# Reordering of the second feature unit's work on ACT, Pool and DVE in the final prompt feed-forward pass, with the last two sample stores moved earlier

A Trainium2 kernel in raw Bass, reviewed for correctness before it was run.

## The reference

~~~python
import math
import jax, jax.numpy as jnp
from jax import lax
import numpy as np
D_MODEL = 1024
BATCH = 1
SEQ = 1024
DEPTH = 1
DEC_BATCH = 1
DEC_SEQ = 512
PAST_LEN = 128
HEAD_DIM = 64
DIFF_HEADS = 4
DIFF_QK_DIM = HEAD_DIM
DIFF_V_DIM = 2 * HEAD_DIM
GQA_HEADS = 8
GQA_KV_HEADS = 2
GQA_GROUP = GQA_HEADS // GQA_KV_HEADS
DIFF_WIDTH = DIFF_HEADS * DIFF_V_DIM
GQA_WIDTH = GQA_HEADS * HEAD_DIM
MIX_WIDTH = DIFF_WIDTH + GQA_WIDTH
COL_SIZES = (DIFF_HEADS * 2 * DIFF_QK_DIM,
             DIFF_HEADS * 2 * DIFF_QK_DIM,
             DIFF_HEADS * DIFF_V_DIM,
             GQA_HEADS * HEAD_DIM,
             GQA_KV_HEADS * HEAD_DIM,
             GQA_KV_HEADS * HEAD_DIM)
IN_COLS = sum(COL_SIZES)
SPLITS = [int(v) for v in np.cumsum(COL_SIZES)[:-1]]
ROPE_THETA = 500000.0
PARTIAL_ROPE_DIM = HEAD_DIM // 4
AXIAL_THETA = 10000.0
GRID_W = 64
Q_BLOCK = 128
N_MEM = 256
XATTN_HEADS = 4
XATTN_HEAD_DIM = D_MODEL // XATTN_HEADS
D_FF = 2816
CONV_WIDTH = 3
EPS = 1e-6
kernel_name = "hybrid_diff_gqa2d_memxattn_convffn_encoder"
def _rmsnorm(x, g):
    x32 = x.astype(jnp.float32)
    y = x32 * lax.rsqrt(jnp.mean(x32 * x32, axis=-1, keepdims=True) + EPS)
    return (y * g.astype(jnp.float32)).astype(x.dtype)
def _rope_cos_sin(pos, dim, theta):
    inv = theta ** (-jnp.arange(0, dim, 2, dtype=jnp.float32) / dim)
    ang = pos.astype(jnp.float32)[:, None] * inv[None, :]
    return jnp.cos(ang), jnp.sin(ang)
def _rotate(x, cos, sin):
    half = x.shape[-1] // 2
    x1 = x[..., :half].astype(jnp.float32)
    x2 = x[..., half:].astype(jnp.float32)
    return jnp.concatenate([x1 * cos - x2 * sin, x1 * sin + x2 * cos], axis=-1).astype(x.dtype)
def _partial_rope(x, cos, sin):
    return jnp.concatenate([_rotate(x[..., :PARTIAL_ROPE_DIM], cos, sin), x[..., PARTIAL_ROPE_DIM:]], axis=-1)
def _axial_rope(x, cos_r, sin_r, cos_c, sin_c):
    h = HEAD_DIM // 2
    return jnp.concatenate([_rotate(x[..., :h], cos_r, sin_r), _rotate(x[..., h:], cos_c, sin_c)], axis=-1)
def _sweep_query_blocks(fn, q):
    S = q.shape[-2]
    nblk = S // Q_BLOCK
    qb = jnp.moveaxis(q.reshape(q.shape[:-2] + (nblk, Q_BLOCK, q.shape[-1])), -3, 0)
    out = lax.map(fn, qb)
    out = jnp.moveaxis(out, 0, -3)
    return out.reshape(out.shape[:-3] + (S, out.shape[-1]))
def _diff_attention(q, k, v, lam):
    scale = DIFF_QK_DIM ** -0.5
    kf = k.astype(jnp.float32)
    def block(qb):
        s = jnp.einsum('bhmqd,bhmkd->bhmqk', qb.astype(jnp.float32), kf) * scale
        p = jax.nn.softmax(s, axis=-1)
        a = p[:, :, 0] - lam * p[:, :, 1]
        return jnp.einsum('bhqk,bhkd->bhqd', a.astype(v.dtype), v)
    return _sweep_query_blocks(block, q)
def _gqa_attention(q, k, v):
    scale = HEAD_DIM ** -0.5
    kf = k.astype(jnp.float32)
    def block(qb):
        s = jnp.einsum('bkgqd,bksd->bkgqs', qb.astype(jnp.float32), kf) * scale
        p = jax.nn.softmax(s, axis=-1)
        return jnp.einsum('bkgqs,bksd->bkgqd', p.astype(v.dtype), v)
    return _sweep_query_blocks(block, q)
def _encoder_layer(x, mem, rope_tabs, layer_idx, norm_mix_g, w_in, lambda_q1, lambda_k1, lambda_q2, lambda_k2,
                   diff_subln_g, gqa_q_norm_g, gqa_k_norm_g, w_out, norm_xattn_g, norm_mem_g, w_xq, w_xkv, w_xo,
                   norm_ffn_g, w_up, conv_w, conv_b, w_down):
    B, S, _ = x.shape
    cos_p, sin_p, cos_r, sin_r, cos_c, sin_c = rope_tabs
    h = _rmsnorm(x, norm_mix_g)
    proj = jnp.einsum('bsd,de->bse', h, w_in)
    dq, dk, dv, gq, gk, gv = jnp.split(proj, SPLITS, axis=-1)
    dq = _partial_rope(dq.reshape(B, S, DIFF_HEADS, 2, DIFF_QK_DIM).transpose(0, 2, 3, 1, 4), cos_p, sin_p)
    dk = _partial_rope(dk.reshape(B, S, DIFF_HEADS, 2, DIFF_QK_DIM).transpose(0, 2, 3, 1, 4), cos_p, sin_p)
    dv = dv.reshape(B, S, DIFF_HEADS, DIFF_V_DIM).transpose(0, 2, 1, 3)
    lambda_init = 0.8 - 0.6 * math.exp(-0.3 * layer_idx)
    lam = (jnp.exp(jnp.sum(lambda_q1.astype(jnp.float32) * lambda_k1.astype(jnp.float32)))
           - jnp.exp(jnp.sum(lambda_q2.astype(jnp.float32) * lambda_k2.astype(jnp.float32)))
           + lambda_init)
    d_out = _diff_attention(dq, dk, dv, lam)
    d_out = _rmsnorm(d_out, diff_subln_g) * (1.0 - lambda_init)
    d_out = d_out.transpose(0, 2, 1, 3).reshape(B, S, DIFF_WIDTH)
    gq = _rmsnorm(gq.reshape(B, S, GQA_HEADS, HEAD_DIM), gqa_q_norm_g)
    gq = gq.reshape(B, S, GQA_KV_HEADS, GQA_GROUP, HEAD_DIM).transpose(0, 2, 3, 1, 4)
    gq = _axial_rope(gq, cos_r, sin_r, cos_c, sin_c)
    gk = _rmsnorm(gk.reshape(B, S, GQA_KV_HEADS, HEAD_DIM), gqa_k_norm_g).transpose(0, 2, 1, 3)
    gk = _axial_rope(gk, cos_r, sin_r, cos_c, sin_c)
    gv = gv.reshape(B, S, GQA_KV_HEADS, HEAD_DIM).transpose(0, 2, 1, 3)
    g_out = _gqa_attention(gq, gk, gv)
    g_out = g_out.transpose(0, 3, 1, 2, 4).reshape(B, S, GQA_WIDTH)
    x = x + jnp.einsum('bse,ed->bsd', jnp.concatenate([d_out, g_out], axis=-1), w_out)
    h = _rmsnorm(x, norm_xattn_g)
    m = _rmsnorm(mem, norm_mem_g)
    n_mem = mem.shape[1]
    q = jnp.einsum('bsd,de->bse', h, w_xq).reshape(B, S, XATTN_HEADS, XATTN_HEAD_DIM)
    kv = jnp.einsum('bmd,de->bme', m, w_xkv).reshape(B, n_mem, 2, XATTN_HEADS, XATTN_HEAD_DIM)
    mk, mv = kv[:, :, 0], kv[:, :, 1]
    s = jnp.einsum('bshd,bmhd->bhsm', q.astype(jnp.float32), mk.astype(jnp.float32)) * (XATTN_HEAD_DIM ** -0.5)
    p = jax.nn.softmax(s, axis=-1)
    o = jnp.einsum('bhsm,bmhd->bshd', p.astype(mv.dtype), mv).reshape(B, S, D_MODEL)
    x = x + jnp.einsum('bsd,de->bse', o, w_xo)
    h = _rmsnorm(x, norm_ffn_g)
    u = jnp.einsum('bsd,df->bsf', h, w_up)
    up = jnp.pad(u, ((0, 0), (1, 1), (0, 0)))
    u = up[:, :-2] * conv_w[0] + up[:, 1:-1] * conv_w[1] + up[:, 2:] * conv_w[2] + conv_b
    a, b = jnp.split(u, 2, axis=-1)
    x = x + jnp.einsum('bsf,fd->bsd', jax.nn.silu(a) * b, w_down)
    return x
def _run_trunk(x, mem, norm_mix_g, w_in, lambda_q1, lambda_k1, lambda_q2, lambda_k2, diff_subln_g,
               gqa_q_norm_g, gqa_k_norm_g, w_out, norm_xattn_g, norm_mem_g, w_xq, w_xkv, w_xo,
               norm_ffn_g, w_up, conv_w, conv_b, w_down, final_norm_g):
    S = x.shape[1]
    rows = S // GRID_W
    pos = jnp.arange(S, dtype=jnp.int32)
    row_idx = jnp.repeat(jnp.arange(rows, dtype=jnp.int32), GRID_W)
    col_idx = jnp.tile(jnp.arange(GRID_W, dtype=jnp.int32), rows)
    cos_p, sin_p = _rope_cos_sin(pos, PARTIAL_ROPE_DIM, ROPE_THETA)
    cos_r, sin_r = _rope_cos_sin(row_idx, HEAD_DIM // 2, AXIAL_THETA)
    cos_c, sin_c = _rope_cos_sin(col_idx, HEAD_DIM // 2, AXIAL_THETA)
    tabs = (cos_p, sin_p, cos_r, sin_r, cos_c, sin_c)
    for l in range(DEPTH):
        x = _encoder_layer(x, mem, tabs, l, norm_mix_g[l], w_in[l], lambda_q1[l], lambda_k1[l], lambda_q2[l],
                           lambda_k2[l], diff_subln_g[l], gqa_q_norm_g[l], gqa_k_norm_g[l], w_out[l],
                           norm_xattn_g[l], norm_mem_g[l], w_xq[l], w_xkv[l], w_xo[l], norm_ffn_g[l],
                           w_up[l], conv_w[l], conv_b[l], w_down[l])
    return _rmsnorm(x, final_norm_g)
def setup_inputs(seed: int = 0) -> dict:
    key = jax.random.key(seed)
    ks = jax.random.split(key, 26)
    f32 = jnp.float32
    def nrm(k, shape, scale):
        return jax.random.normal(k, shape, f32) * scale
    def gain(k, shape):
        return 1.0 + 0.02 * jax.random.normal(k, shape, f32)
    L = DEPTH
    return {
        "x_prompt": nrm(ks[0], (BATCH, SEQ, D_MODEL), 1.0),
        "x_sample": nrm(ks[1], (DEC_BATCH, DEC_SEQ, D_MODEL), 1.0),
        "mem_prompt": nrm(ks[2], (BATCH, N_MEM, D_MODEL), 1.0),
        "mem_sample": nrm(ks[3], (DEC_BATCH, N_MEM, D_MODEL), 1.0),
        "norm_mix_g": gain(ks[4], (L, D_MODEL)),
        "w_in": nrm(ks[5], (L, D_MODEL, IN_COLS), D_MODEL ** -0.5),
        "lambda_q1": nrm(ks[6], (L, DIFF_QK_DIM), 0.1),
        "lambda_k1": nrm(ks[7], (L, DIFF_QK_DIM), 0.1),
        "lambda_q2": nrm(ks[8], (L, DIFF_QK_DIM), 0.1),
        "lambda_k2": nrm(ks[9], (L, DIFF_QK_DIM), 0.1),
        "diff_subln_g": gain(ks[10], (L, DIFF_V_DIM)),
        "gqa_q_norm_g": gain(ks[11], (L, HEAD_DIM)),
        "gqa_k_norm_g": gain(ks[12], (L, HEAD_DIM)),
        "w_out": nrm(ks[13], (L, MIX_WIDTH, D_MODEL), MIX_WIDTH ** -0.5),
        "norm_xattn_g": gain(ks[14], (L, D_MODEL)),
        "norm_mem_g": gain(ks[15], (L, D_MODEL)),
        "w_xq": nrm(ks[16], (L, D_MODEL, D_MODEL), D_MODEL ** -0.5),
        "w_xkv": nrm(ks[17], (L, D_MODEL, 2 * D_MODEL), D_MODEL ** -0.5),
        "w_xo": nrm(ks[18], (L, D_MODEL, D_MODEL), D_MODEL ** -0.5),
        "norm_ffn_g": gain(ks[19], (L, D_MODEL)),
        "w_up": nrm(ks[20], (L, D_MODEL, 2 * D_FF), D_MODEL ** -0.5),
        "conv_w": nrm(ks[21], (L, CONV_WIDTH, 2 * D_FF), 0.5),
        "conv_b": nrm(ks[22], (L, 2 * D_FF), 0.02),
        "w_down": nrm(ks[23], (L, D_FF, D_MODEL), D_FF ** -0.5),
        "final_norm_g": gain(ks[24], (D_MODEL,)),
    }
def reference(x_prompt, x_sample, mem_prompt, mem_sample, norm_mix_g, w_in, lambda_q1, lambda_k1, lambda_q2,
              lambda_k2, diff_subln_g, gqa_q_norm_g, gqa_k_norm_g, w_out, norm_xattn_g, norm_mem_g, w_xq, w_xkv,
              w_xo, norm_ffn_g, w_up, conv_w, conv_b, w_down, final_norm_g):
    y_prompt = _run_trunk(x_prompt, mem_prompt, norm_mix_g, w_in, lambda_q1, lambda_k1, lambda_q2, lambda_k2,
                          diff_subln_g, gqa_q_norm_g, gqa_k_norm_g, w_out, norm_xattn_g, norm_mem_g, w_xq, w_xkv,
                          w_xo, norm_ffn_g, w_up, conv_w, conv_b, w_down, final_norm_g)
    y_sample = _run_trunk(x_sample, mem_sample, norm_mix_g, w_in, lambda_q1, lambda_k1, lambda_q2, lambda_k2,
                          diff_subln_g, gqa_q_norm_g, gqa_k_norm_g, w_out, norm_xattn_g, norm_mem_g, w_xq, w_xkv,
                          w_xo, norm_ffn_g, w_up, conv_w, conv_b, w_down, final_norm_g)
    return (y_prompt, y_sample)
_drawn_inputs = setup_inputs
def setup_inputs(seed=0):
    import zlib
    import numpy as np
    out = dict(_drawn_inputs(seed))
    spreads = {}
    factors = {'norm_mix_g': 2.926,
     'lambda_q1': 3.896,
     'lambda_k2': 8.0,
     'diff_subln_g': 4.718,
     'gqa_q_norm_g': 8.0,
     'gqa_k_norm_g': 8.0,
     'norm_xattn_g': 8.0,
     'norm_mem_g': 8.0,
     'norm_ffn_g': 5.308,
     'conv_b': 4.883,
     'final_norm_g': 2.858}
    for name, (base, spread) in spreads.items():
        noise = np.random.default_rng([zlib.crc32(name.encode()), seed]).standard_normal(out[name].shape)
        drawn = base * np.exp(spread * noise) if base else spread * noise
        out[name] = __import__('jax').numpy.asarray(drawn.astype(out[name].dtype))
    for name, factor in factors.items():
        out[name] = (out[name] * factor).astype(out[name].dtype)
    return out
~~~

## The kernel before

This version passed the check below.

Parts that the change does not touch are left out, as marked.

~~~python
import itertools
import math
from collections import deque, namedtuple
from contextlib import ExitStack
import numpy as np
import concourse.bass as bass
from concourse import mybir
F32 = mybir.dt.float32
F32R = mybir.dt.float32r
ALU = mybir.AluOpType
ACT = mybir.ActivationFunctionType
AX = mybir.AxisListType
P = 128
D = 1024
KT = D // P
SEQS = (1024, 512)
TOK = sum(SEQS)
NT = TOK // P
SEGS = [(0, 1024), (1024, 512)]
N_MEM = 256
MEM_TOK = 2 * N_MEM
MT = MEM_TOK // P
HD = 64
DIFF_HEADS = 4
GQA_HEADS = 8
GQA_GROUPS = 2
X_HEADS = 4
X_HD = D // X_HEADS
D_FF = 2816
FT = D_FF // P
BANK = 512
GRID_W = 64
EPS = 1e-6
LAMBDA_INIT = 0.8 - 0.6 * 1.0
QK_SCALE = HD ** -0.5
X_SCALE = X_HD ** -0.5
DQ0, DK0, DV0 = 0, 512, 1024
GQ0, GK0, GV0 = 1536, 2048, 2176
UNIT = 384
# ... lines 40 to 42 left out
def make_constants(nc, ctx, block):
    ident = ctx.enter_context(nc.sbuf_tensor("ident", [P, P], F32))
    half = ctx.enter_context(nc.sbuf_tensor("minus_half", [P, 8], F32))
    made = ctx.enter_context(nc.semaphore("constants_made"))
# ... lines 47 to 55 left out
UNITS = [("diff", n) for n in range(DIFF_HEADS)] + [("gqa", n) for n in range(GQA_GROUPS)]
NU = len(UNITS)
PT = SEQS[0] // P
HSLOTS, PSLOTS, COLS = 3, 6, 16
NAT = 5 * P
RAWS = 3
PARTS = 4 * X_HEADS
EARLY, FIRST_ACC = 4, 6
HEAD_ORDER = [("mem_load", 0), ("xkv_load", 0), ("mem_load", 1), ("mem_load", 2), ("xkv_load", 1), ("mem_load", 3)]
HEAD_LOADS = {step: (n - len(HEAD_ORDER)) * 1e5 for n, step in enumerate(HEAD_ORDER)}
# ... lines 66 to 85 left out
HOP = {"PE": 0.4, "DVE": 0.08, "ACT": 0.08, "POOL": 0.1}
OVERLAP = {"PE": 0.0, "DVE": 0.08, "ACT": 0.1, "POOL": 0.03}
RING = {"turn": "lo", "qk_turn": "qk_lo", "sumsq": "sub_mean", "spread": "finish"}
PATIENCE = {"PE": 0.0, "DVE": 0.009321, "ACT": 0.270238, "POOL": 1.00686, "SP": 0.0}
SHIFT = {
# ... lines 91 to 178 left out
def plan(pairs, bounds):
# ... lines 180 to 223 left out
    for i in range(NU * NT):
# ... lines 225 to 249 left out
        put("ACT", done + 0.1, 0.65 if diff else 0.9, "nat", (i,), ("proj", (i, 3)), ("rstd", (MT + t,)),
            *([("qk_turn", (i - 2,)), ("v_split", (i - 2,))] if i >= 2 else []))
        late = [("key_out", (X_HEADS - 1, 1)), ("value_store", (X_HEADS - 1, 3)), ("value_store", (X_HEADS - 1, 2))] if i == NT else []
        put("POOL", done + (2.2 if diff else 0.8), 0.85 if diff else 0.6, "v_split", (i,), ("nat", (i,)), *late)
        if diff:
            put("POOL", done + 0.7, 1.5, "rope", (i,), ("nat", (i,)))
# ... lines 256 to 373 left out
def trunk_phase(nc, block, made, sems, a, x_rows, key_scratch, value_scratch, split_x, mix_scratch, ident, half, wo_hi, wo_lo, wo_raw, h_hi, h_lo, h_raw):
# ... lines 375 to 385 left out
    with ExitStack() as ctx:
        def sem(n):
            sems.append(nc.alloc_semaphore(f"t_{n}"))
# ... lines 389 to 433 left out
        ps_s = ctx.enter_context(nc.psum_tensor("t_scores", [P, 2, 1024], F32))
        ps_t = ctx.enter_context(nc.psum_tensor("t_turn", [P, 2, BANK], F32))
        ps_p = ctx.enter_context(nc.psum_tensor("t_proj", [P, BANK], F32))
        ps_o = ctx.enter_context(nc.psum_tensor("t_acc", [P, BANK], F32))
# ... lines 438 to 1154 left out
CH = TOK // BANK
TPC = BANK // P
EB = X_HD // P
XU = X_HEADS * CH
KB = 1024
FLOOR = 17056
H_AT = [64 * KB, 96 * KB, 128 * KB]
SAMPLE = range(SEQS[0] // P, NT)
XO_TILES = [0, 1, 2, 3, 8, 9, 10, 11, 4, 5, 6, 7]
LAST = FT - 1
ST = len(SAMPLE)
PTILES = SEQS[0] // P
S_DOWNS, P_DOWNS = 2 * ST, 2 * PTILES
HK = KT // 2
PRODUCTS = ("w11", "s2", "s1", "w12", "s3", "w22", "s4")
PARTNER = {"w11": "h11", "s2": "t2", "s1": "t1", "w12": "h21", "s3": "t3", "w22": "t4", "s4": "h22"}
PRODUCT_BANK = {"w11": 2, "w12": 2, "s2": 3, "s3": 3, "s1": 0, "s4": 0, "w22": 1}
NP = len(PRODUCTS)
H_OPERANDS = {"h11": (64, 0), "h21": (72, 8), "h22": (80, 24), "t1": (16, 88), "t2": (96, 104), "t3": (112, 120), "t4": (128, 136)}
W_OPERANDS = {"w11": 184, "s2": 160, "s1": 180, "w22": 164, "w12": 168, "s4": 168, "s3": 188}
DOWN_SLOTS = (152, 192, 156)
EDGE = 3 * P
SAMPLE_WEAVE = {3: (0, 1), 4: (2, 3), 5: (4, 5), 6: (6,), 7: (7,)}
PAIRS = (FT - 2) // 2
SUMMED = FT + PAIRS
BLOCKS = ("s2", "s4", "s3", "s1")
DOWN_BLOCKS = ("t1", "t3", "t4", "t2")
DOWNS = ("p7", "p4", "p1", "p6", "p5", "p3", "p2")
ND, FIRST_DOWNS = len(DOWNS), 16
LEAVES = (2, 3, 0, 1)
PAIR_DOWNS = 4 * ND
OPENS = ("p7", "p1", "p2")
LEFT = {"p7": "s3", "p4": "a22", "p1": "a11", "p6": "s2", "p5": "s1", "p3": "s4", "p2": "a12"}
DOWN_WEIGHT = {"p7": "t3", "p4": "t4", "p1": "b11", "p6": "t2", "p5": "t1", "p3": "b22", "p2": "b21"}
LANDS = {"p7": (1, 1), "p4": (1, 0), "p1": (0, 0), "p6": (1, 0), "p5": (1, 1), "p3": (0, 1), "p2": (0, 0)}
S_ORDER = ("p7", "p1", "p4", "p6", "p5", "p2", "p3")
S_LEFT = [LEFT[p] for p in S_ORDER]
SUM_ORDER = ("s3", "s1", "s2", "s4")
S_SLOTS = (172, 176, 188)
S_PER = 2 * ND
S_REST = S_PER * PAIRS
S_ALL = S_REST + 2 * S_DOWNS
S_WEIGHTS = ND * PAIRS + 4
S_WEAVE = ({1: "p7", 3: "p1", 5: "p4", 7: "p6"}, {1: "p5", 3: "p2", 5: "p3"})
def operand_order():
    out = [("w11", 0), ("s1", 0), ("s2", 0), ("s3", 0), ("w22", 0)]
    for i in range(FT):
        more = i < LAST
        out += [("w12", i)] + ([("w11", i + 1), ("s2", i + 1), ("s1", i + 1)] if more else [])
        out += [("s4", i)] + ([("s3", i + 1), ("w22", i + 1)] if more else [])
    return out
def down_order():
    return [(m, p) for m in range(PAIRS) for p in DOWNS] + [(FT - 2, 0), (FT - 2, 1)]
def slot_of(i, name):
    return "w11" if (i, name) == (LAST, "s4") else name
FIRST_SUMS, FIRST_LOWS, PER_TURN = 2, 7, 3
def operand_steps(i):
    first = PER_TURN * (i - FIRST_SUMS)
    if i < FIRST_SUMS:
        return range(0)
    if i < FIRST_LOWS:
        return range(first, 4 * HK if i == FIRST_LOWS - 1 else first + PER_TURN)
    first = 4 * HK + PER_TURN * (i - FIRST_LOWS)
    return range(first, min(first + PER_TURN, 4 * HK + HK * len(H_OPERANDS)))
BY_POOL = (0,)
END_BANKS = [4, 5, 6, 7, 2, 3, 1]
LATE_BLOCKS = 3
BLOCK_BEHIND = {0: ("m_load", (NT - 1,)), 1: ("m_load", (NT - 1,)), **{z: ("m_load", (NT + 1,)) for z in range(SUMMED - LATE_BLOCKS, SUMMED)}}
def rest_plan():
    still = {e: 0.0 for e in ("PE", "DVE", "ACT", "POOL", "SP")}
    steps = Plan({}, {**still, "DVE": 0.4}, still, {"PE": 0.4, "DVE": 0.1, "ACT": 0.1, "POOL": 0.12}, {})
    put = steps.put
    both = 2 * NT
    def unit_at(u):
        return 141 + 17.4 * u
    def tile_at(t):
        return 11.8 * t if t < NT else unit_at(XU - 1) + 6 + 11.8 * (t - NT)
    for k in range(2):
        put("SP", 0.1 + k, 0.5, "x_load", (k,))
    for t in range(both):
# ... lines 1235 to 1280 left out
        put("PE", done + 5.4, 0.87, "norm_turn", (t,), ("scale", (t,)), bank if t else ("acc", (1, 3)))
        late = [("pv", (XU - 1, 1))] if t == NT + TPC else []
        put("ACT", done + 6.7, 1.0, "h_hi", (t,), ("norm_turn", (t,)), *late)
        if not raw(t):
            put("DVE", done + 7.8, 1.22, "h_lo", (t,), ("h_hi", (t,)))
# ... lines 1286 to 1362 left out
def rest_phase(nc, block, a, key_scratch, value_scratch, mix_scratch, o_scratch, x1, x2, sums, x_rows, y_rows, ident, half,
# ... lines 1364 to 1366 left out
    with ExitStack() as ctx:
        sem = lambda n: nc.alloc_semaphore(f"r_{n}")
# ... lines 1369 to 1393 left out
        TOP = 205.25 * KB
# ... lines 1395 to 1398 left out
        HB = BANK // 2
# ... lines 1400 to 1440 left out
        bank = ctx.enter_context(nc.psum_tensor("r_bank", [P, 8 * BANK], F32))
# ... lines 1442 to 1478 left out
        s_silu, s_prod, s_ghi, s_split, s_down, s_add = (sem(n) for n in ("s_silu", "s_prod", "s_ghi", "s_split", "s_down", "s_add"))
        s_room, row_sum_done, row_mean, row_rstd, s_out = (sem(n) for n in ("s_room", "row_sum_done", "row_mean", "row_rstd", "s_out"))
        h_summed, h_op_hi, h_op_done = sem("h_summed"), sem("h_op_hi"), sem("h_op_done")
        block_in, block_sum, block_out = [sem(f"block_in{z}") for z in range(2)], sem("block_sum"), [sem(f"block_out{z}") for z in range(2)]
# ... lines 1483 to 1494 left out
        last_gain, end_down, end_add = sem("last_gain"), sem("end_down"), sem("end_add")
        scaled, out_a, out_b, y_sent = (sem(n) for n in ("scaled", "out_a", "out_b", "y_sent"))
        ready_at = {step: n + 1 for n, step in enumerate(operand_order())}
        down_at = {step: S_WEIGHTS + n for n, step in enumerate(down_order())}
        all_weights = S_WEIGHTS + len(down_at)
        def done_at(i, name):
            return NP * i + PRODUCTS.index(name) + 1
# ... lines 1502 to 1538 left out
        def _(sp):
# ... lines 1540 to 1677 left out
                else:
                    f, c = 2 * m + int(DOWN_WEIGHT[p][1]) - 1, int(DOWN_WEIGHT[p][2]) - 1
                    src = a["w_down"][0][f * P:(f + 1) * P, c * BANK:(c + 1) * BANK]
                sp.dma_start(sd_raw[n % 3][:, :], src).then_inc(wd_in[n % 3], 16)
            def load_operand(i, name):
                if i == 0 and name in ("s1", "w11"):
                    sp.wait_ge(w_split[0 if name == "s1" else 1], FT)
                elif i == 0 and name == "s3":
                    sp.wait_ge(s_down, S_REST + S_DOWNS)
                elif i == 0 and name != "s4":
                    sp.wait_ge(up_done, 2 * LAST + (1 if name == "s2" else 2))
                elif name == "s4":
                    sp.wait_ge(op_done, done_at(i, "w11" if i == LAST else "w12"))
                elif name == "w12":
                    sp.wait_ge(op_done, done_at(i - 1, "s4"))
                else:
                    sp.wait_ge(op_done, done_at(i - 1, name))
                if name in BLOCKS:
                    src = sums[i][BLOCKS.index(name)]
                else:
                    unit, cols = i + FT * (name[1] == "2"), slice(0, BANK) if name[2] == "1" else slice(BANK, D)
                    src = a["w_up_units"][unit][:, cols]
                sp.dma_start(wop_raw[slot_of(i, name)][:, :], src).then_inc(op_in[name], 16)
            def load_down(m, p):
                n = down_at[m, p]
                if n == S_WEIGHTS:
                    sp.wait_ge(up_done, 2 * LAST + 1)
                elif n < S_WEIGHTS + 3:
                    sp.wait_ge(y_sent, 16 * (n - S_WEIGHTS))
                else:
                    sp.wait_ge(pair_down, 4 * (n - S_WEIGHTS - 2))
                if m == FT - 2:
                    src = a["w_down"][0][m * P:(m + 1) * P, p * BANK:(p + 1) * BANK]
                elif DOWN_WEIGHT[p] in DOWN_BLOCKS:
                    src = sums[FT + m][DOWN_BLOCKS.index(DOWN_WEIGHT[p])]
                else:
                    f, c = 2 * m + int(DOWN_WEIGHT[p][1]) - 1, int(DOWN_WEIGHT[p][2]) - 1
                    src = a["w_down"][0][f * P:(f + 1) * P, c * BANK:(c + 1) * BANK]
                sp.dma_start(wd_raw[n % 3][:, :], src).then_inc(wd_in[n % 3], 16)
            def load_last(c):
                sp.wait_ge(op_done, done_at(LAST, "w11"))
                sp.dma_start(we_raw[c][:, :], a["w_down"][0][LAST * P:(LAST + 1) * P, c * BANK:(c + 1) * BANK]).then_inc(we_in, 16)
            def load_rows(t):
                sp.dma_start(x_p[:, t, :], x2[t * P:(t + 1) * P, :]).then_inc(rows_loaded, 16)
            def send_sample(t):
                sp.wait_ge(s_out, LEAVES.index(t) + 1)
                sp.dma_start(y_rows(SAMPLE[t]), x_s[t][:, :]).then_inc(*((y_sent, 16) if t < 2 else (s_room, 16)))
            load(1, 0)
            load(1, 1)
            sp.wait_ge(norm_turned, both)
            for s in range(3):
                sp.wait_ge(y_stored_xo[s], 16 * (NT // 3))
            for z in range(2):
                sp.wait_ge(block_out[z], 16 * 4 * (SUMMED // 2))
            for t in range(ST):
                sp.dma_start(x_s[t][:, :], x2[SAMPLE[t] * P:(SAMPLE[t] + 1) * P, :]).then_inc(rows_loaded, 16)
            load_s(0, "p7")
# ... lines 1735 to 1757 left out
            load_operand(0, "s1")
            load_operand(0, "w11")
            load_s(FT - 1, 0)
            load_operand(0, "s2")
            load_s(FT - 1, 1)
            load_operand(0, "w22")
            load_operand(0, "w12")
            load_operand(0, "s3")
            sp.wait_ge(up_done, 2 * FT)
            sp.dma_start(gain_s[:, :], a["final_norm_g"].partition_broadcast(P)).then_inc(s_room, 16)
            for i in range(FT):
                more = i < LAST
                if more:
                    for name in ("w11", "s2", "s1"):
                        load_operand(i + 1, name)
                m, even = i // 2, i % 2 == 0
                load_operand(i, "s4")
                if i == LAST:
                    load_last(0)
                    load_last(1)
                    load_down(FT - 2, 0)
                    load_down(FT - 2, 1)
                elif even and i:
                    load_down(m - 1, DOWNS[3])
                elif i > 1:
                    load_down(m, DOWNS[0])
                elif i == 1:
                    for t in range(3):
                        load_rows(t)
                if more:
                    load_operand(i + 1, "s3")
                    if even and i:
                        load_down(m - 1, DOWNS[4])
                    elif i > 1:
                        load_down(m, DOWNS[1])
                    if i == 1:
                        for t in range(3, 6):
                            load_rows(t)
                    load_operand(i + 1, "w22")
                    if i == 1:
                        for t in range(6, PTILES):
                            load_rows(t)
                    if even and i:
                        load_down(m - 1, DOWNS[5])
                    load_operand(i + 1, "w12")
                    if i == 0:
                        send_sample(2)
                        send_sample(3)
                        load_down(0, DOWNS[0])
                    if i == 1:
                        send_sample(0)
                        load_down(0, DOWNS[1])
                        send_sample(1)
                    if even and i:
                        load_down(m - 1, DOWNS[6])
                    elif i:
                        load_down(m, DOWNS[2])
            sp.wait_ge(op_done, done_at(LAST, "s2"))
            sp.dma_start(gain_p[:, :], a["final_norm_g"].partition_broadcast(P)).then_inc(last_gain, 16)
            for m, scaled_by, count in ((0, out_b, 1), *((m, out_a, m) for m in range(1, PTILES - 1))):
                sp.wait_ge(scaled_by, count)
                sp.dma_start(y_rows(m), x_p[:, m, :]).then_inc(y_sent, 16)
            for c in range(2):
                cols = slice(c * BANK, (c + 1) * BANK)
                sp.wait_ge(out_a, PTILES - 1 + c)
                sp.dma_start(y_rows(PTILES - 1)[:, cols], x_p[:, PTILES - 1, cols]).then_inc(y_sent, 16)
            sp.wait_ge(y_sent, 16 * (NT - 1))
            sp.wait_ge(s_room, 16 * 3)
        @block.gpsimd
        def _(pool):
            steps = 0
            for _, kind, what in order["POOL"]:
                if kind == "rstd":
                    t, = what
                    pool.wait_ge(mean_done, t + 1)
                    if t >= 2:
                        pool.wait_ge(normed_done, t - 1)
                    nc.gpsimd.tensor_tensor(stat[:, t % 2, 1:2], stat[:, t % 2, 0:1], half[:, 0:1], ALU.pow).then_inc(rstd_done, 1)
                elif kind == "wxq_split":
                    h, part = what
                    if h == 0 and part == 0:
# ... lines 1839 to 1885 left out
            def b_sums(m, name):
# ... lines 1887 to 1895 left out
                nc.gpsimd.tensor_tensor(b_raw[name], x, y, op).then_inc(a_sum, 1)
            def low(i, name):
                slot = slot_of(i, name)
                pool.wait_ge(op_hi, ready_at[name, i])
# ... lines 1900 to 1916 left out
            def sample_rstd(t):
                pool.wait_ge(row_mean, t + 2)
                two = last_stat[:, PTILES + LEAVES[t]:PTILES + LEAVES[t] + 2, 0:1]
                nc.gpsimd.tensor_tensor(two, two, half[:, 0:2].unsqueeze(2), ALU.pow).then_inc(row_rstd, 1)
            def down_low(m, p):
                n = down_at[m, p]
# ... lines 1923 to 1929 left out
            for i in range(1, FT):
                m, even, more = i // 2 - 1, i % 2 == 0, i < LAST
                if even:
                    s_low(m, "p4")
                    for name in ("s1", "s2", "s4"):
                        b_sums(m, name)
                else:
                    if i > 1:
                        s_low(m, "p2")
                        s_low(m, "p3")
                    if more:
                        b_sums(m + 1, "s3")
                if more:
                    up_low(i + 1, 0)
                    for p in ("p6", "p5") if even else ("p7", "p1"):
                        s_low(m if even else m + 1, p)
                    up_low(i + 1, 1)
                else:
                    s_low(FT - 2, 0)
                    s_low(FT - 2, 1)
                    low(0, "w11")
                    low(0, "s1")
                    low(0, "s2")
                    s_low(FT - 1, 0)
                    s_low(FT - 1, 1)
            low(0, "s3")
            low(0, "w22")
            low(0, "w12")
            low(1, "w11")
            low(1, "s2")
            low(1, "s1")
            sample_rstd(0)
            low(0, "s4")
            low(1, "s3")
            low(1, "w22")
            for i in range(1, FT):
                m, even, more = i // 2, i % 2 == 0, i < LAST
                low(i, "w12")
                if i == 1:
                    sample_rstd(2)
                elif i == 2:
                    down_low(0, DOWNS[1])
                if even:
                    down_low(m - 1, DOWNS[2])
                elif i > 1:
                    down_low(m - 1, DOWNS[6])
                if more:
                    low(i + 1, "w11")
                    low(i + 1, "s2")
                if even:
                    a_sums(m - 1, "s1")
                    a_sums(m - 1, "s2")
                    a_sums(m - 1, "s4")
                if more:
                    low(i + 1, "s1")
                low(i, "s4")
                if more:
                    if not even:
                        a_sums(m, "s3")
                    down_low(*((m - 1, DOWNS[3]) if even else (m, DOWNS[0])))
                    low(i + 1, "s3")
                    if i > 1:
                        down_low(*((m - 1, DOWNS[4]) if even else (m, DOWNS[1])))
                    low(i + 1, "w22")
                    if even:
                        down_low(m - 1, DOWNS[5])
            for c in range(2):
                down_low(FT - 2, c)
            for c in range(2):
                last_low(c)
            pool.wait_ge(last_gain, 16)
            def apply_gain(m):
                pool.wait_ge(scaled, BY_POOL.index(m) + 1)
                nc.gpsimd.tensor_tensor(x_p[:, m, :], x_p[:, m, :], gain_p[:, :], ALU.mult).then_inc(out_b, 1)
            for m in range(PTILES):
                pool.wait_ge(row_mean, ST + m + 1)
                nc.gpsimd.tensor_tensor(last_stat[:, m, 0:1], last_stat[:, m, 0:1], half[:, 0:1], ALU.pow).then_inc(row_rstd, 1)
                if m - 1 in BY_POOL:
                    apply_gain(m - 1)
        @block.tensor
        def _(pe):
            def sample_up(i, s, k):
                if k == 0:
                    pe.wait_ge(w_split[s], i + 1)
# ... lines 2014 to 2181 left out
            def product(i, name, k):
                if k == 0:
                    pe.wait_ge(op_ready, ready_at[name, i])
                    if name == "w11":
                        pe.wait_ge(*((c11_out, i) if i else (y_done, both)))
                        if i == 0:
# ... lines 2188 to 2190 left out
                    elif name == "s1":
                        pe.wait_ge(*((c12_done, i) if i else (s_conv_done, 2 * LAST + 1)))
                    elif name == "w12":
                        pe.wait_ge(p1_out, i + 1)
                    elif name == "s3":
                        pe.wait_ge(v_done, i + 1)
                    elif name == "w22":
                        pe.wait_ge(*((c21_done, i) if i else (s_conv_done, 2 * FT)))
                    elif name == "s4":
                        pe.wait_ge(c22_done, i + 1)
                mine, cols = slice(k * P, (k + 1) * P), slice(k * BANK, (k + 1) * BANK)
                opens = name in ("w11", "s2", "s1", "w22")
                slot = slot_of(i, name)
                ins = three(one_bank(PRODUCT_BANK[name]), wop_hi[slot][:, mine], wop_lo[slot][:, mine],
# ... lines 2205 to 2263 left out
        def _(act):
# ... lines 2265 to 2319 left out
            def up_high(i, s):
                act.wait_ge(stage_loaded[s], 16 * (i + 1))
                act.wait_ge(up_done, 2 * (i - 1) + s + 1)
                nc.scalar.copy(w_hi[s][:, :], stage[s][:, :]).then_inc(whi_done, 1)
            def high(i, name):
                slot = slot_of(i, name)
                act.wait_ge(op_in[name], 16 * (i + 1))
# ... lines 2327 to 2368 left out
            for i in range(FT):
                m, even, more = i // 2 - 1, i % 2 == 0, i < LAST
                if even and i:
                    s_high(m, "p4")
                elif i == LAST:
# ... lines 2374 to 2379 left out
                    s_high(FT - 2, 1)
                    high(0, "w11")
                    high(0, "s1")
                elif i > 1:
                    s_high(m, "p2")
# ... lines 2385 to 2387 left out
                sample_mid(i, 0)
                if more:
                    up_high(i + 1, 0)
                    if even and i:
# ... lines 2392 to 2404 left out
                if even and i:
# ... lines 2406 to 2408 left out
                    s_high(m, "p5")
                elif i and more:
                    s_high(m + 1, "p7")
                    s_high(m + 1, "p1")
                elif i:
                    high(0, "s2")
                    s_high(LAST, 0)
                sample_mid(i, 1)
                if more:
                    up_high(i + 1, 1)
            gated_high(LAST)
# ... lines 2420 to 2423 left out
            first, second, whole = slice(0, BANK), slice(BANK, 2 * BANK), slice(0, 2 * BANK)
            def gate_first(i):
                act.wait_ge(op_done, done_at(i, "w12"))
                nc.scalar.copy(gate[:, first], one_bank(PRODUCT_BANK["w12"]))
                act.wait_ge(*((late_prod, i) if i else (s_down, S_ALL)))
                mid(i, 0, first, one_bank(PRODUCT_BANK["w12"]), c11_out)
            def value_whole(i):
                act.wait_ge(c22_done, i + 1)
                act.wait_ge(c21_done, i + 1)
# ... lines 2433 to 2436 left out
            def edge_high(i):
                act.wait_ge(edge_prod, i + 1)
                if i == LAST:
                    act.wait_ge(op_done, done_at(LAST, "w11"))
                    nc.scalar.copy(e_hi[:, edge], conv[:, 0, edge]).then_inc(part_hi, 1)
                else:
                    act.wait_ge(pair_down, pair_at(PAIRS - 1, "p6"))
                    nc.scalar.copy(f_hi[:, edge], g_raw[0][:, edge]).then_inc(part_hi, 1)
            def silu_late(i):
                act.wait_ge(late_conv, i + 1)
                nc.scalar.activation(conv[:, 0, rest], conv[:, 0, rest], ACT.Silu).then_inc(late_silu, 1)
# ... lines 2448 to 2457 left out
            def w11_out(i):
                act.wait_ge(op_done, done_at(i, "w11"))
                act.wait_ge(*((value_conv, i) if i else (s_split, 2)))
                nc.scalar.copy(value[:, second], one_bank(PRODUCT_BANK["w11"])).then_inc(p1_out, 1)
            high(0, "s3")
            high(0, "w22")
            high(0, "w12")
            w11_out(0)
            high(1, "w11")
            high(1, "s2")
            sample_square(2)
            sample_square(3)
            high(1, "s1")
            gate_first(0)
            high(0, "s4")
            sample_square(0)
            sample_square(1)
            silu_edge(0)
            high(1, "s3")
            value_whole(0)
            high(1, "w22")
            for i in range(1, FT):
                m, even, more = i // 2, i % 2 == 0, i < LAST
                high(i, "w12")
                act.wait_ge(c12_done, i)
                mid(i - 1, 0, second, gate[:, second], late_mid)
                w11_out(i)
                if i == 2:
                    down_high(0, DOWNS[1])
                if even:
                    down_high(m - 1, DOWNS[2])
                elif i > 1:
                    down_high(m - 1, DOWNS[6])
                if more:
                    high(i + 1, "w11")
                else:
                    edge_high(LAST - 1)
                silu_late(i - 1)
                if more:
                    high(i + 1, "s2")
                if even:
                    a_high(m - 1, "a22")
                if more:
                    high(i + 1, "s1")
                else:
                    late_high(LAST - 1)
                gate_first(i)
                if even:
                    a_high(m - 1, "a11")
                    a_high(m - 1, "s2")
                high(i, "s4")
                if more:
                    down_high(*((m - 1, DOWNS[3]) if even else (m, DOWNS[0])))
                silu_edge(i)
                if even:
                    a_high(m - 1, "s1")
                    a_high(m - 1, "s4")
                    a_high(m - 1, "a12")
                elif more:
                    a_high(m, "s3")
                if more:
                    high(i + 1, "s3")
                    if i > 1:
                        down_high(*((m - 1, DOWNS[4]) if even else (m, DOWNS[1])))
                value_whole(i)
                if more:
                    high(i + 1, "w22")
                if even:
                    down_high(m - 1, DOWNS[5])
            for c in range(2):
                down_high(FT - 2, c)
            for c in range(2):
                last_high(c)
            edge_high(LAST)
            act.wait_ge(c12_done, FT)
            mid(LAST, 0, second, gate[:, second], late_mid)
            silu_late(LAST)
            late_high(LAST)
            def by_rstd(m):
                act.wait_ge(row_rstd, 2 + m + 1)
                nc.scalar.mul(x_p[:, m, :], x_p[:, m, :], last_stat[:, m, 0:1]).then_inc(scaled, 1)
            for m in range(PTILES):
                for c in range(2):
                    cols = slice(c * BANK, (c + 1) * BANK)
                    act.wait_ge(end_add, 2 * m + c + 1)
                    if m:
                        act.wait_ge(row_sum_done, ST + 2 * m + c - 1)
                    nc.scalar.activation(junk_p[:, cols], x_p[:, m, cols], ACT.Square, scale=D ** -0.5,
                                         accum_out=last_stat[:, m, c:c + 1]).then_inc(row_sum_done, 1)
                if m - 1 in BY_POOL:
                    by_rstd(m - 1)
        @block.vector
        def _(dve):
# ... lines 2551 to 2750 left out
            def prompt_adds(i, part):
                if i > 1:
                    first_add = PAIR_DOWNS * (i // 2 - 1) + FIRST_DOWNS * (i % 2)
                    cuts = (0, 4, 7, 11, 13, 16) if i % 2 == 0 else (0, 3, 5, 8, 10, 12)
                    for n in range(cuts[part], cuts[part + 1]):
                        prompt_add(first_add + n)
            def sample_scale(t):
                nc.vector.scalar_tensor_tensor(x_s[t][:, :], x_s[t][:, :], last_stat[:, PTILES + t, 0:1], gain_s[:, :], ALU.mult,
                                               ALU.mult).then_inc(s_out, 1)
            edge, rest = slice(0, EDGE), slice(EDGE, 2 * BANK)
            first, second = slice(0, BANK), slice(BANK, 2 * BANK)
            def add_s4(i):
                dve.wait_ge(op_done, done_at(i, "s4"))
                dve.wait_ge(v_done, i + 1)
                nc.vector.tensor_tensor(gate[:, second], one_bank(PRODUCT_BANK["s4"]), gate[:, second], ALU.add).then_inc(c12_done, 1)
            def late_shifts(i):
                dve.wait_ge(late_mid, i + 1)
                two_shifts(i, 0, (slice(BANK, 2 * BANK), slice(BANK - 1, 2 * BANK - 1)),
                           (slice(BANK - 1, 2 * BANK - 1), slice(BANK, 2 * BANK)), late_conv)
            def edge_shifts(i):
                dve.wait_ge(c11_out, i + 1)
                two_shifts(i, 0, (slice(1, BANK), slice(0, BANK - 1)), (slice(0, BANK - 1), slice(1, BANK)), edge_conv)
# ... lines 2773 to 2787 left out
                dve.wait_ge(v_done, i + 1)
                nc.vector.tensor_tensor(value[:, second], one_bank(PRODUCT_BANK["s1"]), value[:, first], ALU.add).then_inc(c22_done, 1)
            def subtract_w22(i):
                dve.wait_ge(op_done, done_at(i, "w22"))
                dve.wait_ge(c22_done, i + 1)
                nc.vector.tensor_tensor(value[:, first], value[:, first], one_bank(PRODUCT_BANK["w22"]), ALU.subtract).then_inc(c21_done, 1)
            def sample_mean(t):
                dve.wait_ge(row_sum_done, LEAVES.index(t) + 1)
                nc.vector.tensor_scalar(last_stat[:, PTILES + t, 0:1], last_stat[:, PTILES + t, 0:1], EPS, None, ALU.add).then_inc(row_mean, 1)
            for n in range(S_DOWNS):
                sample_add(LAST, n)
            add_s2(0)
            sample_mean(2)
            sample_mean(3)
            add_s3_s1(0)
            edge_shifts(0)
            subtract_w22(0)
            dve.wait_ge(s_room, 16)
            dve.wait_ge(row_rstd, 1)
            sample_scale(2)
            add_s4(0)
            value_shifts(0)
            gated(0, edge, edge_silu, edge_prod)
            sample_mean(0)
            sample_mean(1)
            sample_scale(3)
            for i in range(1, FT):
                m, even, more = i // 2, i % 2 == 0, i < LAST
                if i > 1:
                    add_s4(i - 1)
                if i == 2:
                    sample_scale(1)
                if i == LAST:
                    gated_low(i - 1, edge, 1)
                late_shifts(i - 1)
                add_s2(i)
                gated(i - 1, rest, late_silu, late_prod)
                if i > 1:
                    a_low(m - 1, "a22" if even else "s4")
                if i == LAST:
                    gated_low(i - 1, rest, 2)
                elif i == 2:
                    dve.wait_ge(rows_loaded, 16 * (ST + PTILES))
                prompt_adds(i, 0)
                edge_shifts(i)
                if i > 1:
                    a_low(m - 1, "a11" if even else "a12")
                prompt_adds(i, 1)
                add_s3_s1(i)
                prompt_adds(i, 2)
                if even:
                    a_low(m - 1, "s2")
                elif 1 < i < LAST:
                    a_low(m, "s3")
                subtract_w22(i)
                if i == 1:
                    dve.wait_ge(row_rstd, 2)
                    sample_scale(0)
                    value_shifts(i)
                    a_low(0, "s3")
                elif i == LAST:
                    prompt_add(PAIR_DOWNS * PAIRS - 4)
                    dve.wait_ge(value_mid, FT)
                    two_shifts(i, 1, (slice(1, EDGE), slice(0, EDGE - 1)), (slice(0, EDGE), slice(1, EDGE + 1)), value_conv)
                    prompt_add(PAIR_DOWNS * PAIRS - 3)
                    add_s4(i)
                else:
                    prompt_adds(i, 3)
                    if even:
                        a_low(m - 1, "s1")
                    value_shifts(i)
                prompt_adds(i, 4)
                gated(i, edge, edge_silu, edge_prod)
            gated_low(LAST, edge, 3)
            two_shifts(LAST, 1, (rest, slice(EDGE - 1, 2 * BANK - 1)), (slice(EDGE, 2 * BANK - 1), slice(EDGE + 1, 2 * BANK)), value_conv)
            late_shifts(LAST)
            def last_add(n):
                t, cols = n // 2, slice(n % 2 * BANK, (n % 2 + 1) * BANK)
                dve.wait_ge(end_down, n + 1)
                nc.vector.tensor_tensor(x_p[:, t, cols], one_bank(END_BANKS[n % len(END_BANKS)]), x_p[:, t, cols], ALU.add).then_inc(end_add, 1)
            last_add(0)
            dve.wait_ge(value_conv, FT + 1)
            gated(LAST, rest, late_silu, late_prod)
            last_add(1)
            gated_low(LAST, rest, 4)
            def mean(m):
# ... lines 2874 to 2877 left out
            def scale(m, cols=slice(0, D)):
                dve.wait_ge(row_rstd, 2 + m + 1)
                nc.vector.scalar_tensor_tensor(x_p[:, m, cols], x_p[:, m, cols], last_stat[:, m, 0:1], gain_p[:, cols], ALU.mult,
                                               ALU.mult).then_inc(out_a, 1)
# ... lines 2882 to 2910 left out
def build(nc, a):
# ... lines 2912 to 2916 left out
    dram = lambda n, s, d=F32: nc.dram_tensor(n, s, d, kind="Internal").ap()
# ... lines 2918 to 2968 left out
def kernel(**inputs):
# ... lines 2970 to 2973 left out
    for name, value in {**inputs, **rope_tables(), **laid_out(inputs)}.items():
# ... lines 2975 to 2979 left out
        aps[name] = nc.dram_tensor(f"in_{name}", value.shape, mybir.dt.from_np(value.dtype), kind="ExternalInput").ap()
    for name, s in (("prompt", SEQS[0]), ("sample", SEQS[1])):
        aps[f"y_{name}"] = nc.dram_tensor(f"out_{name}", (1, s, D), F32, kind="ExternalOutput").ap()
# ... lines 2983 to 2986 left out
~~~

## The change

The change shortens the start of the prompt up-projection, where the second unit (`i == 1`) still shares the engines with the last sample rows. Operand `s4` of that unit is split earlier on ACT and Pool, so its product, and the `add_s4` that follows, finish inside the same trip. The last two sample tiles are scaled together and stored together before the `w22` load, and both down-weight slots that wait on them now wait for both stores. ACT's `silu_late`, `gate_first` and `value_whole` and DVE's `edge_shifts` are moved to fit that order.

~~~diff
--- before.py
+++ after.py
@@ -1199,10 +1199,11 @@
 def operand_order():
     out = [("w11", 0), ("s1", 0), ("s2", 0), ("s3", 0), ("w22", 0)]
     for i in range(FT):
         more = i < LAST
-        out += [("w12", i)] + ([("w11", i + 1), ("s2", i + 1), ("s1", i + 1)] if more else [])
-        out += [("s4", i)] + ([("s3", i + 1), ("w22", i + 1)] if more else [])
+        late = [("s4", i)] if i == 1 else []
+        out += [("w12", i)] + ([("w11", i + 1), *late, ("s2", i + 1), ("s1", i + 1)] if more else [])
+        out += ([] if late else [("s4", i)]) + ([("s3", i + 1), ("w22", i + 1)] if more else [])
     return out
 def down_order():
     return [(m, p) for m in range(PAIRS) for p in DOWNS] + [(FT - 2, 0), (FT - 2, 1)]
 def slot_of(i, name):
@@ -1702,9 +1703,9 @@
                 n = down_at[m, p]
                 if n == S_WEIGHTS:
                     sp.wait_ge(up_done, 2 * LAST + 1)
                 elif n < S_WEIGHTS + 3:
-                    sp.wait_ge(y_sent, 16 * (n - S_WEIGHTS))
+                    sp.wait_ge(y_sent, 16 * 2)
                 else:
                     sp.wait_ge(pair_down, 4 * (n - S_WEIGHTS - 2))
                 if m == FT - 2:
                     src = a["w_down"][0][m * P:(m + 1) * P, p * BANK:(p + 1) * BANK]
@@ -1792,8 +1793,11 @@
                         load_down(m, DOWNS[1])
                     if i == 1:
                         for t in range(3, 6):
                             load_rows(t)
+                    if i == 1:
+                        send_sample(0)
+                        send_sample(1)
                     load_operand(i + 1, "w22")
                     if i == 1:
                         for t in range(6, PTILES):
                             load_rows(t)
@@ -1804,11 +1808,9 @@
                         send_sample(2)
                         send_sample(3)
                         load_down(0, DOWNS[0])
                     if i == 1:
-                        send_sample(0)
                         load_down(0, DOWNS[1])
-                        send_sample(1)
                     if even and i:
                         load_down(m - 1, DOWNS[6])
                     elif i:
                         load_down(m, DOWNS[2])
@@ -1974,16 +1976,19 @@
                 elif i > 1:
                     down_low(m - 1, DOWNS[6])
                 if more:
                     low(i + 1, "w11")
+                    if i == 1:
+                        low(i, "s4")
                     low(i + 1, "s2")
                 if even:
                     a_sums(m - 1, "s1")
                     a_sums(m - 1, "s2")
                     a_sums(m - 1, "s4")
                 if more:
                     low(i + 1, "s1")
-                low(i, "s4")
+                if i != 1:
+                    low(i, "s4")
                 if more:
                     if not even:
                         a_sums(m, "s3")
                     down_low(*((m - 1, DOWNS[3]) if even else (m, DOWNS[0])))
@@ -2483,32 +2488,43 @@
                 mid(i - 1, 0, second, gate[:, second], late_mid)
                 w11_out(i)
                 if i == 2:
                     down_high(0, DOWNS[1])
+                if i <= 2:
+                    silu_late(i - 1)
                 if even:
                     down_high(m - 1, DOWNS[2])
                 elif i > 1:
                     down_high(m - 1, DOWNS[6])
                 if more:
                     high(i + 1, "w11")
                 else:
                     edge_high(LAST - 1)
-                silu_late(i - 1)
+                if i > 2:
+                    silu_late(i - 1)
+                if i == 1:
+                    high(i, "s4")
                 if more:
                     high(i + 1, "s2")
                 if even:
                     a_high(m - 1, "a22")
                 if more:
+                    if i == 1:
+                        gate_first(i)
                     high(i + 1, "s1")
                 else:
                     late_high(LAST - 1)
-                gate_first(i)
+                if i > 1:
+                    gate_first(i)
                 if even:
                     a_high(m - 1, "a11")
                     a_high(m - 1, "s2")
-                high(i, "s4")
+                if i > 1:
+                    high(i, "s4")
                 if more:
                     down_high(*((m - 1, DOWNS[3]) if even else (m, DOWNS[0])))
+                if i == 1:
+                    value_whole(i)
                 silu_edge(i)
                 if even:
                     a_high(m - 1, "s1")
                     a_high(m - 1, "s4")
@@ -2518,9 +2534,10 @@
                 if more:
                     high(i + 1, "s3")
                     if i > 1:
                         down_high(*((m - 1, DOWNS[4]) if even else (m, DOWNS[1])))
-                value_whole(i)
+                if i > 1:
+                    value_whole(i)
                 if more:
                     high(i + 1, "w22")
                 if even:
                     down_high(m - 1, DOWNS[5])
@@ -2812,26 +2829,28 @@
             sample_mean(1)
             sample_scale(3)
             for i in range(1, FT):
                 m, even, more = i // 2, i % 2 == 0, i < LAST
-                if i > 1:
+                if i > 2:
                     add_s4(i - 1)
-                if i == 2:
-                    sample_scale(1)
                 if i == LAST:
                     gated_low(i - 1, edge, 1)
                 late_shifts(i - 1)
                 add_s2(i)
                 gated(i - 1, rest, late_silu, late_prod)
+                if i == 1:
+                    dve.wait_ge(row_rstd, 2)
+                    sample_scale(0)
+                    sample_scale(1)
                 if i > 1:
                     a_low(m - 1, "a22" if even else "s4")
                 if i == LAST:
                     gated_low(i - 1, rest, 2)
                 elif i == 2:
                     dve.wait_ge(rows_loaded, 16 * (ST + PTILES))
                 prompt_adds(i, 0)
-                edge_shifts(i)
                 if i > 1:
+                    edge_shifts(i)
                     a_low(m - 1, "a11" if even else "a12")
                 prompt_adds(i, 1)
                 add_s3_s1(i)
                 prompt_adds(i, 2)
@@ -2840,10 +2859,10 @@
                 elif 1 < i < LAST:
                     a_low(m, "s3")
                 subtract_w22(i)
                 if i == 1:
-                    dve.wait_ge(row_rstd, 2)
-                    sample_scale(0)
+                    edge_shifts(i)
+                    add_s4(i)
                     value_shifts(i)
                     a_low(0, "s3")
                 elif i == LAST:
                     prompt_add(PAIR_DOWNS * PAIRS - 4)
~~~

## The check

The check is the build for the chip, then a run in the instruction-level simulator with its race detector on. The run must end, and the outputs must be finite and agree with the reference within bounds. The ways it can end:

A. it passes
B. a data race: two accesses to the same memory (SBUF, PSUM or DRAM) that nothing orders, a PSUM bank conflict among them
C. a semaphore race: a wait that different increments can meet, or an increment or clear that is not ordered with a wait and can change what the wait sees
D. deadlock or hang: instructions wait on each other for ever, whether the build finds the cycle, the simulator stops, or the run times out
E. NaN or inf turns up in an output or on the way
F. wrong values: finite, but they differ from the reference by more than the check allows
G. a read of memory that was never written or still holds another tile's data, or an access out of bounds
H. the build refuses the kernel: no space, an operand or instruction that the hardware rules do not allow, or a check of the builder such as low-precision accumulation
I. the chip stops the program with an error

## The review, before the run

**Operand order (a mistake here misnumbers every later operand).** `ready_at` comes from `operand_order()`, and both `op_hi` and `op_ready` are counted by it.
- For `i == 1` the list is now w12(1), w11(2), s4(1), s2(2), s1(2), s3(2), w22(2).
- ACT issues `high` in exactly that order, and Pool issues `low` in that order, with the old `s4` call guarded by `if i != 1` (Pool) and `if i > 1` (ACT).
- Trip 0 is written out before the loop and still matches. Trips from 2 on are unchanged, and `i == LAST` still gets its `s4`.

**Slot shared by `w12` and `s4` (both 168).** SP loads s4(1) after `op_done >= done_at(1, "w12")`, and `high(1, "s4")` waits on that load. w12(2) is loaded after s4(1) is done. Safe.

**Deadlock, trip 1.**
- ACT's `high(1, "s4")` needs only PE through w12(1). That product needs `p1_out >= 2`, from `w11_out(1)` earlier on ACT, and Pool's `low(1, "w12")`.
- `silu_late(0)` needs `late_shifts(0)`, which needs only the `mid` issued before it.
- `gate_first(1)` needs `late_prod >= 1`, from `gated(0, rest)`, which follows `silu_late(0)`.
- DVE's `row_rstd >= 2` needs `sample_rstd(2)`, right after `low(1, "w12")`.
- DVE's `add_s4(1)` needs s4(1). That needs `low(1, "s4")` and `c22_done >= 2`, and `add_s3_s1(1)` is already behind DVE.
- `value_whole(1)` now precedes `silu_edge(1)`. It needs `c22_done` and `c21_done` at 2, both issued before `edge_shifts(1)`. No cycle.
- SP stops at `s_out >= 3` and `>= 4` before loading w22(2). Both `sample_scale` calls come before any DVE wait that could need that load.

**Counts.**
- `c12_done`: unit 0 before the loop, unit 1 in trip 1, units 2 to 20 in trips 3 to 21 (`if i > 2`), unit 21 in the last branch. That makes 22, which is FT.
- `s_out` order stays 2, 3, 0, 1, matching `LEAVES`.
- `y_sent`: two sample stores, then 7 + 2 prompt stores, so 11 = NT - 1.
- Both early `load_down` calls wait for 32. With two stores in flight, 32 is the only value that proves both landed, so the slot reuse is covered.

**Data reuse.**
- `gate[:, first]` is overwritten by `gate_first(1)` after ACT has waited on `late_conv` and on the earlier `edge_conv`, so the shifts of unit 0 have read it.
- `gate[:, second]`: `add_s4(1)` waits `v_done >= 2`. Its reader `mid(1, ...)` waits `c12_done >= 2`, and `late_shifts(1)` waits `late_mid`. `edge_shifts(1)` touches only the first half.
- `conv[:, 1]`: `value_whole(1)` follows `gate_first(1)`, which has waited for `gated(0, rest)`.
- Scaling `x_s[1]` earlier is covered by the same `row_rstd >= 2`, since `sample_rstd(2)` processes two tiles at once.

**PSUM.** Bank 0: s4(1) waits `c22_done`, and s1(2) waits `c12_done >= 2`. Bank 2: w11(2) waits `c11_out >= 2`. Bank 3: s3 waits `v_done`. Bank 1: w22(2) waits `c21_done >= 2`. None depends on the old DVE order. The PSUM page of the Trainium skill forbids two engines in one bank and quadrant at once, and these waits keep them apart.

**Shifts.** The call order late(0), edge(1), value(1) is the same as before, so any running count inside `two_shifts` is unaffected.

**Least trust.** `c12_done >= 2` is now signalled before `value_shifts(1)`, `a_low(0, "s3")` and `gated(1, edge)`. A consumer that silently relied on it for those would now race. The visible ones have their own waits: `value_conv` in `w11_out(2)`, and `late_prod >= 2` in `gate_first(2)`. Bodies of `mid`, `gated` and `a_low` are not shown.

Numerics and shapes are untouched.

Chances: A 88%, B 5%, C 1%, D 4%, E 0.3%, F 1%, G 0.3%, H 0.3%, I 0.1%.

Forecast: A

## The result

The version passed the check. It also gave the right result on a Trainium2 chip.

## An earlier try

An earlier version of this change failed with a semaphore race:

~~~text
SemaphoreRace: SP (I-15357) waits for semaphore $253 r_y_sent >= 16, which can be met by SP (I-15347) (incremented it to 16) and also by SP (I-15349) (incremented it to 32): on hardware the wait may pass after either.
~~~

From that version to this one:

~~~diff
--- before.py
+++ after.py
@@ -1698,19 +1698,19 @@
                 else:
                     unit, cols = i + FT * (name[1] == "2"), slice(0, BANK) if name[2] == "1" else slice(BANK, D)
                     src = a["w_up_units"][unit][:, cols]
                 sp.dma_start(wop_raw[slot_of(i, name)][:, :], src).then_inc(op_in[name], 16)
             def load_down(m, p):
                 n = down_at[m, p]
                 if n == S_WEIGHTS:
                     sp.wait_ge(up_done, 2 * LAST + 1)
                 elif n < S_WEIGHTS + 3:
-                    sp.wait_ge(y_sent, 16 * (n - S_WEIGHTS))
+                    sp.wait_ge(y_sent, 16 * 2)
                 else:
                     sp.wait_ge(pair_down, 4 * (n - S_WEIGHTS - 2))
                 if m == FT - 2:
                     src = a["w_down"][0][m * P:(m + 1) * P, p * BANK:(p + 1) * BANK]
                 elif DOWN_WEIGHT[p] in DOWN_BLOCKS:
                     src = sums[FT + m][DOWN_BLOCKS.index(DOWN_WEIGHT[p])]
                 else:
                     f, c = 2 * m + int(DOWN_WEIGHT[p][1]) - 1, int(DOWN_WEIGHT[p][2]) - 1
                     src = a["w_down"][0][f * P:(f + 1) * P, c * BANK:(c + 1) * BANK]
~~~

## Which parts matter

Each of these was run through the same check:

- the change without its part at lines 1203 to 1706 (from `out += [("w12", i)] + ([("w11", i + 1), ("s2", i + 1), ("s1", i + 1)] `) of the kernel before: failed with a semaphore race ("SemaphoreRace: SP (I-15357) waits for semaphore $253 r_y_sent >= 16, which can be met by SP (I-15347) (incremented it to 16) and also by SP (I-15349) (incremented it to 32): on hardware the wait may pass after either.")
- the change without its part at lines 1796 to 1978 (from `load_operand(i + 1, "w22")`) of the kernel before: read memory that it had not written, or went out of bounds ("RuntimeError: Attempt to read data for sbuf tensor r_s4_lo_14339 (id: 250) accessed memory that's potentially conflicting with /   - r_s4_raw_14346 (line 1370, ")
- the change without its part at lines 2825 to 2845 (from `if i > 1:`) of the kernel before: deadlocked ("DeadlockException: Deadlock detected! / simulate(): machine quiescent with 46 timeline(s) still parked — deadlock: /   core 0 I-15349: parked on SemWait { wait: SyncWait { sync_type: semaphore, id: 121, ant_name: Some("r_s_out"), wait_mode: sem_ge_imm, wait_value: Some(4), wait_reg: None }, receive_overhead_ns: 0 }")

## Why

**Two stores on one semaphore.** In trip `i == 1`, SP now issues `send_sample(0)` and `send_sample(1)` before `load_operand(i + 1, "w22")`. Both stores count on `y_sent`. The next waits on it are in `load_down(0, DOWNS[1])` and `load_down(0, DOWNS[2])`.

In the old code only one store had been issued when SP waited for 16, so 16 could only mean that store. With both in flight, 16 can come from either. The earlier try kept `16 * (n - S_WEIGHTS)` and was refused for this: `r_y_sent >= 16` "can be met by" two SP instructions. The run without the part at lines 1203 to 1706 gave the same message. The final `sp.wait_ge(y_sent, 16 * 2)` is met only when both stores are complete.

This is the case in the Trainium skill's page "DMA: Bandwidth & Descriptors": a partial count on a semaphore shared by two DMAs in flight proves neither.

The new value depends on the moved sends. With the old placing, SP would wait for 32 in `load_down(0, DOWNS[1])` before it had issued `send_sample(1)`, which comes later in its own stream. That slip alone was not run; the run that put the sends back reported another failure first.

**Operand numbers.** `ready_at` numbers the operands from `operand_order()`. Counted out, `w12` of unit 1 is 13, `w11` of unit 2 is 14, `s4` of unit 1 is now 15, `s2` of unit 2 is 16 and `s1` is 17. ACT's `high` and Pool's `low` follow that order.

The run without lines 1796 to 1978 drops Pool's new `low(i, "s4")`. Counting from the hunk header, the old call stands at line 1985, outside that range, so its guard `if i != 1` stayed and unit 1's `s4` had no `low` at all. Pool's fifteenth `low` is then `s2` of unit 2. If each `low` raises `op_ready` by one (its body is left out above), PE's wait for 15 passes although `s4` has no low part. The tool reported a read of `r_s4_lo` in bytes potentially conflicting with `r_s4_raw`, which fits. Restoring the old `operand_order` alone was not run; the run that restored it also restored the wait for 16, and the `y_sent` race was what it reported.

**The sample scales.** In code order, SP's `send_sample(1)` stands in trip 1 before the `w22` load. It waits for `s_out >= LEAVES.index(1) + 1`, which is 4. DVE scales tiles 2 and 3 before its loop, and now tiles 0 and 1 in trip 1, after `gated(i - 1, rest, late_silu, late_prod)`. That makes four increments.

The run without lines 2825 to 2845 loses the new `sample_scale(1)`. The old call under `if i == 2` lies at lines 2818 and 2819, outside the range, so it stayed removed. `s_out` stops at 3, and the message shows an instruction parked on `r_s_out` with value 4. This was an increment that no instruction makes, not a cycle between engines. The same run also lost `add_s4(1)`, which `if i > 2` still skips in trip 2, so `c12_done` was one short as well. DVE's complete old order beside the new SP order was not run.

**`c12_done`.** `add_s4(1)` now stands in trip 1, and `if i > 2` skips it in trip 2. The total stays at FT, one per unit. Had the guard stayed at `i > 1`, unit 1 would be added twice; not run.

**What is not settled.** ACT's moves of `silu_late`, `gate_first`, `value_whole` and `high(i, "s4")` were not left out in any run. The runs removed several edits at once, so they do not separate edits within a part. No timing is shown.

## On a chip

This version also gave the right result on a Trainium2 chip, so correctness there does not rest on the simulator alone. A simulator pass by itself leaves open the order in which the two DMAs on `y_sent` complete on hardware; by the skill's DMA page nothing orders them, and the full count, which the code now waits for, is what shows that both have landed. Nothing shown says whether the new order is faster.

## The review in hindsight

The forecast was right. The step that decided it was "With two stores in flight, 32 is the only value that proves both landed": the earlier try failed on exactly the wait for 16.

Two more of its counts were borne out. It listed the operand order as w12(1), w11(2), s4(1), s2(2) and matched it on ACT and Pool, and the run without Pool's new call stopped on a read of `r_s4_lo`. It also counted the `s_out` order as 2, 3, 0, 1, and the run that lost the last of those `sample_scale` calls hung on 4.

Its place of least trust, the earlier `c12_done`, showed no fault, and no run tested it alone. One link is not spelled out: the wait for 32 in `load_down(0, DOWNS[1])` is only satisfiable because `send_sample(1)` moved ahead of it in SP's own stream. The review states that both stores are in flight but does not name the hang that the old placing would give.

## What to carry to other kernels

When a store is moved so that two DMAs counting on one semaphore are in flight together, recheck every wait on it: a wait for the first one's count can now be met by either, so wait for the sum and make sure both are issued before that wait. When a wait number comes from a position in a list, change the list and every engine that produces in that order together, and count to the operand that moved. When a call is moved by guarding the old place and adding a new one, count the calls per trip: here a missing one led to a hang in one run and, as far as the message shows, to a read of an operand that was never made in another.
